# A change to a kernel

A Trainium2 kernel in raw Bass. Each change is traced through the code before it is run; then its result is given, and at the end why.

## The inputs

From the reference program:

~~~python
D_MODEL = 1024
BATCH = 1
SEQ = 512
DEPTH = 2
CHUNK = 64
N_MIXERS = 4
Q_BLOCK = 128
EPS = 1e-6
SUBLN_EPS = 1e-5
NEG = -1e30
N_BUCKETS = 32
MAX_DISTANCE = 128
N_ATT_HEADS = 8
DA_HEADS = N_ATT_HEADS
DA_DIM = D_MODEL // (2 * DA_HEADS)
DA_VDIM = 2 * DA_DIM
CONV_WIDTH = 31
SA_HEADS = N_ATT_HEADS
SA_DIM = D_MODEL // SA_HEADS
SA_LATENT = 256
IDX_HEADS = 8
IDX_DIM = 64
TOPK_MAX = 256
SA_QBLOCK = 64
SA_IN = D_MODEL + SA_LATENT + IDX_HEADS * IDX_DIM + IDX_DIM + IDX_HEADS
SG_CHUNK = 128
SG_WIDTH = 2 * D_MODEL
SG_GROUPS = 8
FFN_DIM = 2816
FFN_CONV = 3
kernel_name = "hybrid_streaming_interleaved_trunk"
~~~

The reference program's inputs, by name, type and shape:

~~~text
x: float32 [1, 512, 1024]
c: float32 [1, 1024]
rel_table: float32 [32, 8]
ada_w: float32 [2, 1024, 6144]
ada_b: float32 [2, 6144]
norm_g: float32 [2, 2, 1024]
final_g: float32 [1024]
da_w_in: float32 [1, 1024, 3072]
da_lam: float32 [1, 4, 64]
da_subln_g: float32 [1, 128]
da_w_out: float32 [1, 1024, 1024]
cv_w_pw1: float32 [1, 1024, 2048]
cv_b_pw1: float32 [1, 2048]
cv_w_dw: float32 [1, 31, 1024]
cv_b_dw: float32 [1, 1024]
cv_ln_g: float32 [1, 1024]
cv_ln_b: float32 [1, 1024]
cv_w_pw2: float32 [1, 1024, 1024]
cv_b_pw2: float32 [1, 1024]
sa_w_in: float32 [0, 1024, 1864]
sa_kv_g: float32 [0, 256]
sa_w_uk: float32 [0, 256, 8, 128]
sa_w_uv: float32 [0, 256, 8, 128]
sa_w_out: float32 [0, 1024, 1024]
sg_w_in: float32 [0, 1024, 4096]
sg_b_in: float32 [0, 4096]
sg_ln_g: float32 [0, 2048]
sg_ln_b: float32 [0, 2048]
sg_w_s: float32 [0, 8, 128, 128]
sg_b_s: float32 [0, 8, 128]
sg_w_out: float32 [0, 2048, 1024]
sg_b_out: float32 [0, 1024]
ff_w_up: float32 [2, 1024, 5632]
ff_w_dw: float32 [2, 3, 5632]
ff_b_dw: float32 [2, 5632]
ff_w_down: float32 [2, 2816, 1024]
~~~

## The kernel

This version passes the check below. Parts that the changes do not touch are left out, as marked.

~~~python
from contextlib import ExitStack
from math import exp
import numpy as np
import concourse.bass as bass
from concourse import mybir
F32 = mybir.dt.float32
F32R = mybir.dt.float32r
ALU = mybir.AluOpType
ACT = mybir.ActivationFunctionType
P = 128
D = 1024
S = 512
DK = D // P
HEADS = 8
HD = D // (2 * HEADS)
QT = S // P
CHUNK = 64
FF = 2816
FM = FF // P
# ... lines 20 to 30 left out
TRI = (0, 1, 3, 6, 10)
PARAMS = {}
PARAM_COLS = 0
for _name, _n in (("c", DK), ("ada_b", 96), ("norm_g", 32), ("final_g", DK), ("subln_g", 1),
                  ("b_pw1", 16), ("b_dw", 8), ("ln_g", 8), ("ln_b", 8), ("b_pw2", 8),
                  ("w_dw", 8 * TAPS), ("ff", 2 * FM * 8)):
    PARAMS[_name] = PARAM_COLS
    PARAM_COLS += _n
class Phase:
    def __init__(self, group, tile, per_group, groups):
        self.group, self.tile, self.per_group, self.groups = group, tile, per_group, groups
        self.bodies = groups // 2
    def chunks(self, j):
        return DOWN_K[j] if self in (DOWN0, DOWN1) else DK
# ... lines 45 to 48 left out
UP0 = OUT.after(2, FM)
DOWN0 = UP0.after(3, DK)
PW1 = DOWN0.after(2, DK)
PW2 = PW1.after(2, DK // 2)
UP1 = PW2.after(2, FM)
DOWN1 = UP1.after(3, DK)
HEAD_FROM_2 = Phase(2, 6, 3, HEADS - 2)
PW1_FROM_2 = Phase(PW1.group + 2, PW1.tile + 4, 2, DK - 2)
LATE0 = 4 + 8 * HEADS
# ... lines 58 to 64 stand in the diff
HI_AT = (0, 2 * DK, 3 * DK, 5 * DK)
POOL_TAPS, PE_TAPS = 7, 5
MORE_PE_TAPS = {6: 2, 7: 5}
def pe_taps_of(t):
    return PE_TAPS + MORE_PE_TAPS.get(t, 0)
PRODS = POOL_TAPS
SHIFT_TILES = 3
class Count:
# ... lines 73 to 81 left out
    def now(self, back=0):
        v = self.start + self.n - back
        return v + self.i * self.step if self.step else v
    def end_loop(self, bodies):
        assert self.n == self.step, (self.n, self.step)
        self.start += bodies * self.step
        self.step, self.i, self.n = 0, 0, 0
def trunk(nc, w_tiles, ada_w, params, x_in, consts, table, lam, scratch, out):
    with ExitStack() as ctx:
        cursor = [(nc.sbuf_base + 63) // 64 * 64]
        def at(name, shape, dtype, offset):
            return nc.alloc_sbuf_tensor_at(name, shape, dtype, offset=offset)
        offset_of = {}
        def sb(name, shape, dtype=F32):
            t = at(name, shape, dtype, cursor[0])
            offset_of[name] = cursor[0]
            cursor[0] += (4 * int(np.prod(shape[1:])) + 63) // 64 * 64
            return t
        def sem(name):
            return ctx.enter_context(nc.semaphore(name))
        x = sb("x", [P, DK, S])
        prm = sb("prm", [P, PARAM_COLS])
        mod = sb("mod", [P, 96])
        gain = sb("gain", [P, 4, DK])
        small = sb("small", [P, 64])
        cact = sb("cact", [P, DK])
# ... lines 108 to 113 stand in the diff
        h_base = cursor[0]
        h_hi = sb("h_hi", [P, DK, S], F32R)
        h_lo = sb("h_lo", [P, DK, S], F32R)
        pad_g = sb("pad_g", [P, S + 2])
        pad_v = sb("pad_v", [P, S + 2])
        tmp0 = sb("tmp0", [P, S])
        tmp1 = sb("tmp1", [P, S])
        rms = sb("rms", [P, S])
# ... lines 122 to 132 stand in the diff
        for n in ("q_hi", "q_lo", "k_hi", "k_lo"):
            qk[n] = sb(n, [P, 2, S], F32R)
        q_hi, q_lo, k_hi, k_lo = (qk[n] for n in ("q_hi", "q_lo", "k_hi", "k_lo"))
        v_t = sb("v_t", [P, S])
        v_hi = sb("v_hi", [P, QT, P], F32R)
        v_lo = sb("v_lo", [P, QT, P], F32R)
        bias = sb("bias", [P, HEADS, S])
# ... lines 140 to 143 left out
        o_base = cursor[0]
        o_t = sb("o_t", [P, HEADS, S])
        assert cursor[0] <= end
        acc = at("acc", [P, S], F32, offset_of["pad_g"])
        o_sq = at("o_sq", [P, S], F32, offset_of["pad_v"])
        tables = at("tables", [P, RELS_PAD + 2 * P], F32, o_base)
# ... lines 150 to 152 left out
        v_even = at("v_even", [P, S], F32, offset_of["v_hi"])
        v_odd = at("v_odd", [P, S], F32, offset_of["v_lo"])
        tab = at("tab", [N_BUCKETS, HEADS], F32, o_at)
        rel_rows = at("rel_rows", [HEADS, RELS_PAD], F32, o_at + 64)
        lam_t = at("lam_t", [P, 4, HD], F32, o_at + 64 + 4 * RELS_PAD)
        lam_p = at("lam_p", [P, 2, HD], F32, o_at + 64 + 4 * RELS_PAD + 16 * HD)
        first_sums = ((acc[:], v_t[:]), (v_even[:], v_odd[:]))
        ada_first = at("ada_first", [P, 4, 2, S], F32, qk_base)
        a_lo_at = offset_of["a_lo"]
# ... lines 162 to 168 stand in the diff
        acc_p = sb("acc_p", [P, 2, S])
        prod = sb("prod", [P, PRODS, S])
        sig = sb("sig", [P, S])
        diag = sb("diag", [P, 2, pe_taps_of(DK - 1), P])
        delta = sb("delta", [P, S])
        rstd = sb("rstd", [P, S])
        dev_sq = sb("dev_sq", [P, DK, S])
        assert cursor[0] <= end
        psum = ctx.enter_context(nc.psum_tensor("psum", [P, 8, S], F32))
        SC, PT, OB = 3, 5, 7
        first_turns = (tmp0[:], tmp1[:], pad_v[:, 2:S + 2])
        WARM = 3
        def turn(n, m):
            return psum[:, 4 + m % 3] if n else first_turns[m % 3]
        ACC_B, ACC_A, TAPS_PE, SHIFT_AT = 4, 5, 6, 7
        SUM_AT, SQ_AT = 0, 1
        DELTA_AT, RSTD_AT, SILU_AT = 4, 5, 6
# ... lines 186 to 191 left out
        ada_late_landed = [sem(f"ada_late_landed{n}") for n in range(4)]
# ... lines 193 to 215 left out
        ada_mm = sem("ada_mm")
        q_done, k_done, sc_done, pt_done = sem("q_done"), sem("k_done"), sem("sc_done"), sem("pt_done")
        o_done, ms_done, ysum_mm, dsq_mm = sem("o_done"), sem("ms_done"), sem("ysum_mm"), sem("dsq_mm")
        dve_step = sem("dve_step")
        dve_setup = sem("dve_setup")
        ada_used = sem("ada_used")
        sq_added = sem("sq_added")
        t_ready, h_ready = sem("t_ready"), sem("h_ready")
        sc_read = sem("sc_read")
# ... lines 225 to 233 left out
        def col(name, n=0):
            if isinstance(n, int):
                return prm[:, PARAMS[name] + n:PARAMS[name] + n + 1]
            return prm[:, bass.ds(n + PARAMS[name], 1)]
        def mcol(n):
            return mod[:, n:n + 1] if isinstance(n, int) else mod[:, bass.ds(n, 1)]
        def tile_of(t, n):
            return t[:, n, :] if isinstance(n, int) else t[:, bass.ds(n, 1), :].rearrange("p o s -> p (o s)")
        def f(t):
            return t.bitcast(F32)
        def lin(i, base, step):
            return base + step * i if isinstance(i, int) else i * step + base
        def piece(t, n):
            return t[n] if isinstance(n, int) else t[bass.ds(n, 1)].rearrange("o p n -> p (o n)")
# ... lines 248 to 252 left out
        def slot_of(ph, i, l):
            pg = ph.per_group
            if ph is OUT and isinstance(i, int) and i == 1 and l < 2:
                return 2 + 3 * l
            return 3 * (l // pg) + l % pg
        def z_of(i, mp):
            w = P * (i + 1)
            at_ = 2 * P * TRI[i] + mp * w
            return z[:, at_:at_ + w]
# ... lines 262 to 265 left out
        def _(sp):
            sp.dma_start(prm[:], params).then_inc(params_in, 16)
            for p in range(4):
                sp.dma_start(ada_first[:, p].rearrange("p k n -> p (k n)"), ada_w[p]).then_inc(ada_first_landed[p], 16)
                sp.dma_start(x[:, 2 * p:2 * p + 2], x_in[:, 2 * p:2 * p + 2]).then_inc(x_landed[p], 16)
                if p == 0:
                    sp.dma_start(tables[:], consts[:, 0:RELS_PAD + 2 * P]).then_inc(consts_in, 16)
            def load_tile(ph, i, l):
                pg = ph.per_group
                if not (isinstance(i, int) and ph.tile + 2 * pg * i + l < 2):
                    sp.wait_ge(lo_done, lin(i, ph.tile + l - 1, 2 * pg))
                words = ph.chunks(l % pg) * P
                buf = (ph.tile + l) % 2
                sp.dma_start(w_raw[:, buf].rearrange("p k n -> p (k n)")[:, 0:words],
                             piece(w_tiles, lin(i, ph.tile + l, 2 * pg))[:, 0:words]).then_inc(raw_landed[buf], 16)
            for p in range(4, 16):
# ... lines 282 to 284 left out
                sp.wait_ge(ada_used, 2 * (p - 3))
                sp.dma_start(ada_first[:, p % 4].rearrange("p k n -> p (k n)"), ada_w[p])\
# ... lines 287 to 289 left out
            def load_ada(it, c, n):
                if not (isinstance(it, int) and it == 0 and c == 0 and n < 2):
                    sp.wait_ge(ada_used, lin(it, 2 * (16 + 4 * c + n - 1), 16))
                sp.dma_start(ada_buf[:, n % 2].rearrange("p k n -> p (k n)"), piece(ada_w, lin(it, 16 + 4 * c + n, 8)))\
                  .then_inc(ada_landed[n % 2], 16)
            with sp.Fori(0, 3) as it:
# ... lines 296 to 301 left out
                for n in range(4):
                    if n < 2:
                        load_tile(OUT, 0, 2 * c + n)
                    load_ada(3, c, n)
            for l in range(4):
                load_tile(OUT, 1, l)
            def load_mid(i, n):
# ... lines 309 to 318 stand in the diff
            with sp.Fori(1, MID + 1) as i:
                for c in range(2):
                    for l in (2 * c, 2 * c + 1):
                        load_tile(UP0, i, l)
                    for n in (2 * c, 2 * c + 1):
                        load_mid(i - 1, n)
            with sp.Fori(MID + 1, UP0.bodies) as i:
                for l in range(4):
                    load_tile(UP0, i, l)
            for l in range(6):
                load_tile(DOWN0, 0, l)
            sp.wait_ge(used, DOWN0.group)
# ... lines 331 to 341 stand in the diff
            for ph in (PW2, UP1, DOWN1):
                with sp.Fori(0, ph.bodies) as i:
                    for l in range(2 * ph.per_group):
                        load_tile(ph, i, l)
            for m in range(DK):
                sp.wait_ge(t_ready, 4 * DK + m + 1)
                sp.dma_start(out[:, m], x[:, m]).then_inc(store, 16)
            sp.wait_ge(store, 16 * DK)
        @block.gpsimd
        def _(pool):
            nc.gpsimd.memset(ones[:], 1.0).then_inc(ones_ready, 1)
# ... lines 353 to 358 left out
            def conv_part(i, c):
# ... lines 360 to 362 left out
                nc.gpsimd.tensor_tensor(acc_p[:, c], prod[:, b % PRODS], prod[:, (b + 1) % PRODS],
                                        ALU.add).then_inc(pool_conv, 2)
                for n in range(2, POOL_TAPS):
                    pool.wait_ge(prod_ready, lin(i, b + n + 1, 2 * POOL_TAPS))
                    pool.wait_ge(pool_conv, lin(i, b + n, 2 * POOL_TAPS))
                    nc.gpsimd.tensor_tensor(acc_p[:, c], acc_p[:, c], prod[:, (b + n) % PRODS],
                                            ALU.add).then_inc(pool_conv, 1)
            def bias_copy(g, par):
                nc.gpsimd.tensor_copy(tmps[par][:], tile_of(bias, g)).then_inc(bias_ready, 1)
# ... lines 372 to 374 left out
            for h in range(HEADS):
                pool.wait_ge(pt_read, 3 + h)
                nc.gpsimd.tensor_tensor(bias[:, h, S - P:S], bias[:, h, S - P:S], mask, ALU.add)\
# ... lines 378 to 382 left out
            with pool.Fori(0, 3) as it:
                for c in range(2):
                    for j in range(3):
                        lo_tile(HEAD_FROM_2, it, 3 * c + j)
                    pool.wait_ge(sc_read, lin(it, SC0 + 8 * (c + 1), 16))
                    bias_copy(lin(it, c + 2, 2), c)
            for i in range(OUT.bodies):
                for l in range(4):
                    lo_tile(OUT, i, l)
            for ph in (UP0, DOWN0):
                with pool.Fori(0, ph.bodies) as i:
# ... lines 394 to 397 left out
            with pool.Fori(0, PW1.bodies - 1) as i:
# ... lines 399 to 402 left out
            for c in range(2):
                for l in (2 * c, 2 * c + 1):
                    lo_tile(PW2, 0, l)
                conv_part(PW1.bodies - 1, c)
# ... lines 407 to 412 left out
            for ph in (UP1, DOWN1):
                with pool.Fori(0, ph.bodies) as i:
# ... lines 415 to 417 left out
        def _(act):
# ... lines 419 to 422 left out
            nc.scalar.activation(cact[:], prm[:, PARAMS["c"]:PARAMS["c"] + DK], ACT.Silu).then_inc(act_setup, 1)
# ... lines 424 to 442 left out
            def load_table(function):
                nc.scalar.activation(sm(TABLE), ones[:, 0:1], function)
# ... lines 445 to 457 left out
            def hi_of_h(n, m):
                act.wait_ge(t_ready, 8 * n + m + 1)
                nc.scalar.activation(h_hi[:, m], turn(n, m), ACT.Identity,
                                     bias=mod[:, SHIFT[n] + m:SHIFT[n] + m + 1]).then_inc(h_hi_ready, 1)
# ... lines 462 to 502 left out
            def attend_act(it, c, splits, next_qk, highs=False):
                def exp_of(i, mp):
                    act.wait_ge(sc_read, lin(it, SC0 + 8 * c + 2 * i + mp + 1, 16))
# ... lines 506 to 553 left out
                nc.scalar.activation(tile_of(o_t, lin(it, c, 2)), psum[:, OB], ACT.Copy).then_inc(o_copied, 1)
# ... lines 555 to 558 left out
                for m in range(EARLY if isinstance(it, int) and c == 0 else 0):
# ... lines 560 to 567 left out
            with act.Fori(0, 3) as it:
# ... lines 569 to 573 left out
            def squares(i, c, base, per_group):
                for j in range(per_group):
# ... lines 576 to 578 left out
                    nc.scalar.activation(tmps[n % 2][:], tile_of(x, lin(i, n, 2 * per_group)),
                                         ACT.Square).then_inc(sq_ready, 1)
            def residual_phase(ph, then, base, per_group):
                if ph.bodies == 2:
# ... lines 583 to 586 left out
                else:
                    with act.Fori(0, ph.bodies - 1) as i:
# ... lines 589 to 591 left out
                for c in range(2):
                    if c:
                        load_table(ACT.Ln)
                    squares(ph.bodies - 1, c, base, per_group)
                    if then and c == 0:
                        split_group(then, 0, 0)
            def up_phase(ph, then, layer):
                def group(i, c, nxt):
                    w = [col("ff", lin(i, 8 * (FM * layer + c) + n, 16)) for n in range(8)]
                    m = lin(i, c, 2)
                    act.wait_ge(used, lin(i, ph.group + c + 1, 2))
                    if not (isinstance(i, int) and i == 0):
                        act.wait_ge(act_ready, lin(i, FM * layer + c - 1, 2))
# ... lines 605 to 610 left out
                    act.wait_ge(conv_g, lin(i, FM * layer + c + 1, 2))
                    nc.scalar.activation(psum[:, 2 * c], taps_g[c], ACT.Silu).then_inc(silu_done, 1)
                    split_tile(nxt[0], nxt[1], nxt[0].per_group * nxt[2] + 1)
                    act.wait_ge(gated, lin(i, FM * layer + c + 1, 2))
                    nc.scalar.activation(tile_of(a_hi, m), psum[:, 2 * c], ACT.Copy).then_inc(a_hi_done, 1)
# ... lines 616 to 620 left out
                with act.Fori(1, ph.bodies - 1) as i:
# ... lines 622 to 624 left out
                for c in range(2):
                    group(ph.bodies - 1, c, (then, 0, c))
            residual_phase(OUT, UP0, 0, 2)
            norm_act(1, UP0)
            up_phase(UP0, DOWN0, 0)
            residual_phase(DOWN0, PW1, DK, 1)
            norm_act(2, PW1)
            def conv_group(i, c, nxt, beside=()):
                act.wait_ge(used, lin(i, PW1.group + c + 1, 2))
                if not (isinstance(i, int) and i == 0 and c == 0):
# ... lines 635 to 638 left out
                if not (isinstance(i, int) and i == 0):
                    act.wait_ge(taps_mm, lin(i, c - 1, 2))
                for n in range(pe_taps_of(2 * i + c) if isinstance(i, int) else PE_TAPS):
# ... lines 642 to 645 left out
                for n in range(POOL_TAPS):
                    b = POOL_TAPS * c + n
                    if not (isinstance(i, int) and i == 0 and b < PRODS):
# ... lines 649 to 661 left out
            with act.Fori(1, PW1.bodies - 1) as i:
# ... lines 663 to 672 left out
            conv_group(PW1.bodies - 1, 0, (PW2, 0, 0))
            for n in range(1, 4):
                dev_square(n)
            conv_group(PW1.bodies - 1, 1, (PW2, 0, 1), [lambda n=n: dev_square(n) for n in range(4, DK - 1)])
# ... lines 677 to 685 left out
            for m in range(DK):
                at_ = psum[:, SILU_AT + m % 2]
# ... lines 688 to 690 left out
                nc.scalar.activation(at_, y[:, m], ACT.Silu, bias=col("ln_b", m)).then_inc(ln_silu, 1)
                act.wait_ge(ln_silu, m + 1)
                nc.scalar.activation(h_hi[:, m], at_, ACT.Copy).then_inc(h_hi_ready, 1)
# ... lines 694 to 696 left out
            residual_phase(DOWN1, None, 3 * DK, 1)
            norm_act(4)
        @block.tensor
        def _(pe):
            def mm3(dst, slot, k, rhs_hi, rhs_lo, first, last):
                nc.tensor.matmul(dst, w_hi[:, slot, k], rhs_hi, start=first, stop=False)
                nc.tensor.matmul(dst, w_hi[:, slot, k], rhs_lo, start=False, stop=False)
# ... lines 704 to 713 stand in the diff
            nc.tensor.matmul(psum[0:HEADS, PT, :], tab[:], onehot[:, 0:S], start=True, stop=True).then_inc(pt_done, 1)
            nc.tensor.matmul(psum[0:HEADS, PT + 1, 0:RELS_PAD - S], tab[:], onehot[:, S:RELS_PAD],
                             start=True, stop=True).then_inc(pt_done, 1)
            def square_sum(n, last):
                first = DK * (n + 1) - last
                pe.wait_ge(sq_added, first)
                nc.tensor.matmul(psum[:, OB], ones[:], rms[:], start=True, stop=False)
                for m in range(DK - last, DK):
                    pe.wait_ge(sq_ready, DK * n + m + 1)
                    nc.tensor.matmul(psum[:, OB], ones[:], tmps[m % 2][:], start=False,
                                     stop=(m == DK - 1)).then_inc(sq_added, 1)
            def keep_warm(n):
                with pe.Fori(0, n):
                    nc.tensor.matmul(psum[:, WARM, 0:P], ones[:], ones[:], start=True, stop=True)
            def first_ada(ch):
                pe.wait_ge(ada_used, 8 * (ch + 1))
                if ch >= 2:
                    pe.wait_ge(sc_read, ch - 1)
                ada_product(SC + ch % 2, *first_sums[ch % 2])
# ... lines 733 to 738 left out
            for m in range(DK):
                pe.wait_ge(sq_ready, m + 1)
                nc.tensor.matmul(psum[:, OB], ones[:], tmps[m % 2][:], start=(m == 0),
# ... lines 742 to 744 left out
            def head_products(it, c, steps, base=0):
# ... lines 746 to 749 left out
                if not (isinstance(it, int) and it == 0 and base + c == 0):
                    pe.wait_ge(qk_lo, lin(it, 2 * (c + base), 4))
                for k in range(DK):
                    if isinstance(it, int) and it == 0 and base + c == 0:
# ... lines 754 to 763 left out
                if not (isinstance(it, int) and it == 0 and base + c == 0):
# ... lines 765 to 771 left out
            def attention_steps(it, c):
                def scores(i):
# ... lines 774 to 776 left out
                    for mp in range(2):
                        pe.wait_ge(sc_read, lin(it, SC0 + 8 * c + 2 * i + mp - 1, 16))
# ... lines 779 to 787 left out
                def turn_v():
                    pe.wait_ge(v_copied, lin(it, c + 1, 2))
                    entry_free(0)
                    for j in range(QT):
                        last = nc.tensor.transpose(psum[:, PT, P * j:P * (j + 1)], v_t[:, P * j:P * (j + 1)], ident[:])
                    last.then_inc(pt_done, 1)
                def turn_p(i):
                    pe.wait_ge(p_ready, lin(it, 4 * c + i + 1, 8))
                    entry_free(1 + i)
                    for j in range(i + 1):
                        last = nc.tensor.transpose(psum[:, PT + (i + 1) % 2, P * j:P * (j + 1)],
                                                   z_of(i, 0)[:, P * j:P * (j + 1)], ident[:])
                    last.then_inc(pt_done, 1)
                def output():
                    pe.wait_ge(pt_read, lin(it, PT0 + 6 * c + 5, 12))
                    pe.wait_ge(ms_read, lin(it, c + 1, 2))
                    for j in range(QT):
# ... lines 805 to 807 left out
                        last = nc.tensor.matmul(dst, v_lo[:, j], pt_hi[:, j, P * j:S], start=False, stop=(j == QT - 1))
                    last.then_inc(o_done, 1)
                def ada():
                    pe.wait_ge(ada_used, lin(it, 8 * (CH0 + c + 1), 16))
                    entry_free(5)
                    ada_product(PT + 1, acc[:])
                def mean_square():
                    pe.wait_ge(o_squared, lin(it, c + 1, 2))
                    nc.tensor.matmul(psum[:, OB], ones[:], o_sq[:], start=True, stop=True).then_inc(ms_done, 1)
# ... lines 817 to 821 left out
            with pe.Fori(0, 3) as it:
# ... lines 823 to 825 left out
            def out_chunk(c, k):
# ... lines 827 to 829 left out
                for j in range(2):
                    last = mm3(psum[:, 2 * c + j], 3 * c + j, k, h_hi[:, k], h_lo[:, k], k == 0, k == DK - 1)
                if k == DK - 1:
                    last.then_inc(used, 1)
# ... lines 834 to 836 left out
            for gap, steps in sorted(attention_steps(3, 1).items()):
                for step in steps if gap != 14 else ():
                    step()
                for c, k in chunks[gap]:
                    if (c, k) == (1, 0):
                        pe.wait_ge(sc_read, SC0 + 8 * HEADS)
# ... lines 843 to 846 left out
            def pair(ph, i, c, ready=None, beside=()):
                weights_ready(ph, i, c, 2)
                for k in range(DK):
                    if ready is not None:
                        pe.wait_ge(h_ready, ready + k + 1)
                    for j in range(2):
                        last = mm3(psum[:, 2 * c + j], slot_of(ph, i, 2 * c + j), k, h_hi[:, k], h_lo[:, k],
# ... lines 854 to 857 left out
                last.then_inc(used, 1)
            def pairs(ph, ready, bank_sem, bank_at, bank_step):
# ... lines 860 to 862 left out
                if ph.bodies == 2:
# ... lines 864 to 867 left out
                with pe.Fori(1, ph.bodies) as i:
# ... lines 869 to 871 left out
            def down(ph, layer):
                def group(i, c):
                    weights_ready(ph, i, c, 3)
                    n = 0
                    for j in range(3):
                        for k in range(DOWN_K[j]):
                            if isinstance(i, int) and i == 0 and c == 0:
                                pe.wait_ge(act_ready, FM * layer + n + 1)
                            last = mm3(psum[:, 2 * c], 3 * c + j, k, a_hi[:, n], a_lo[:, n], n == 0, n == FM - 1)
                            n += 1
                    last.then_inc(used, 1)
                for c in range(2):
                    pe.wait_ge(act_ready, FM * (layer + 1) - 1 + c)
# ... lines 885 to 888 left out
            keep_warm(18)
            def late_ada(total, first, n):
                pe.wait_ge(ada_used, lin(n, 8 * (first + 1), 8))
                pe.wait_ge(sc_read, lin(n, LATE0 + first - MID_CH, 1))
                ada_product(4, total[:])
# ... lines 894 to 898 left out
            with pe.Fori(1, MID + 1) as i:
                up0_pair(i, 0)
                late_ada(acc_mid, MID_CH, i - 1)
                up0_pair(i, 1)
            with pe.Fori(MID + 1, UP0.bodies) as i:
                for c in range(2):
                    up0_pair(i, c)
            group = down(DOWN0, 0)
            with pe.Fori(1, DOWN0.bodies) as i:
# ... lines 908 to 918 stand in the diff
                if t:
                    pe.wait_ge(y_ready, t + 2)
                for n in range(pe_taps_of(t)):
                    tap = POOL_TAPS + n
                    last = nc.tensor.matmul(psum[:, TAPS_PE], diag[:, t % 2, n], u_pad[:, t % 2, tap:tap + S],
                                            start=(n == 0), stop=(n == pe_taps_of(t) - 1))
                last.then_inc(taps_mm, 1)
            def shift_sum(m):
                pe.wait_ge(y_ready, m + 3)
                last = nc.tensor.matmul(psum[:, SHIFT_AT], ones[:], y[:, m], start=(m == 0),
                                        stop=(m == SHIFT_TILES - 1))
                if m == SHIFT_TILES - 1:
                    last.then_inc(ysum_mm, 1)
            def dev_sums(n):
# ... lines 933 to 937 left out
                if m >= SHIFT_TILES:
                    last = nc.tensor.matmul(psum[:, SUM_AT], ones[:], y[:, m], start=(n == 0), stop=(n == DK - 1))
                if n == DK - 1:
                    last.then_inc(ysum_mm, 1)
                pe.wait_ge(devsq_ready, n + 1)
                pe.wait_ge(shift_ready, 1)
                nc.tensor.matmul(psum[:, SQ_AT], ones[:], dev_sq[:, n], start=(n == 0),
                                 stop=(n == DK - 1)).then_inc(dsq_mm, 1)
            for t in range(DK):
# ... lines 947 to 952 stand in the diff
            pe.wait_ge(u_ready, DK - 1)
            for n in range(4):
                dev_sums(n)
            pe_taps(DK - 1)
            for n in range(4, DK):
                dev_sums(n)
            keep_warm(24)
            pairs(PW2, 4 * DK, x_done, 2 * DK, 2)
            square_sum(3, 2)
            keep_warm(18)
            pairs(UP1, 5 * DK, act_ready, FM, 1)
            group = down(DOWN1, 1)
            with pe.Fori(1, DOWN1.bodies) as i:
# ... lines 966 to 970 left out
        def _(dve):
# ... lines 972 to 975 left out
            def lambda_sums():
# ... lines 977 to 979 left out
                dve.wait_ge(dve_step, own.now())
                V.reduce_sum(sm(LSUM, 2), lam_p[:], mybir.AxisListType.X).then_inc(dve_setup, 1)
                V.tensor_scalar(sm(SUB_G), col("subln_g"), 1.0 - LAMBDA_INIT, None, ALU.mult).then_inc(o_normed, 1)
            def add_squares(n, buf):
                dve.wait_ge(sq_ready, n)
                V.tensor_tensor(rms[:], rms[:], tmps[buf][:], ALU.add).then_inc(sq_added, 1)
            dve.wait_ge(dve_step, own.now())
            def ada_part(buf, k, total, first_at):
                scalar = cact[:, k:k + 1]
                if k == 0:
                    V.tensor_scalar(total, buf, scalar, None, ALU.mult).then_inc(ada_used, 1)
                else:
                    dve.wait_ge(ada_used, first_at)
                    V.scalar_tensor_tensor(out=total, in0=buf, scalar=scalar, in1=total,
                                           op0=ALU.mult, op1=ALU.add).then_inc(ada_used, 1)
            def first_chunk(ch):
                for n in range(4):
                    p = 4 * ch + n
                    dve.wait_ge(ada_first_landed[p % 4], 16 * (p // 4 + 1))
                    for kk in range(2):
                        k, total = 2 * n + kk, first_sums[ch % 2][kk]
                        if k == 0 and ch >= 2:
                            dve.wait_ge(ada_mm, ch - 1)
                        if n == 0:
                            V.tensor_scalar(total, ada_first[:, p % 4, kk], cact[:, k:k + 1], None, ALU.mult)\
                             .then_inc(ada_used, 1)
                        else:
                            dve.wait_ge(ada_used, 2 * p + kk - 1)
                            V.scalar_tensor_tensor(out=total, in0=ada_first[:, p % 4, kk], scalar=cact[:, k:k + 1],
                                                   in1=total, op0=ALU.mult, op1=ALU.add).then_inc(ada_used, 1)
            def first_out(ch):
                to = FIRST_AT[ch]
                dve.wait_ge(ada_mm, ch + 1)
                V.tensor_tensor(mod[:, to:to + 4], psum[:, SC + ch % 2, 0:4],
                                prm[:, PARAMS["ada_b"] + to:PARAMS["ada_b"] + to + 4], ALU.add).then_inc(sc_read, 1)
            def gain_of(n, lo, hi):
                s, g = SHIFT[n] + DK, PARAMS["norm_g"] + DK * n
                V.tensor_scalar(gain[:, n, lo:hi], mod[:, s + lo:s + hi], 1.0, None, ALU.add)\
                 .then_inc(dve_step, own.tick())
                dve.wait_ge(dve_step, own.now())
                V.tensor_tensor(gain[:, n, lo:hi], gain[:, n, lo:hi], prm[:, g + lo:g + hi], ALU.mult)\
                 .then_inc(dve_step, own.tick())
                dve.wait_ge(dve_step, own.now())
            def norm_tiles(n, lo, hi):
                for m in range(lo, hi + 1):
                    if m < hi:
                        if m >= 3:
                            dve.wait_ge(h_ready, HI_AT[n] + m - 2)
                        V.scalar_tensor_tensor(out=turn(n, m), in0=x[:, m], scalar=gain[:, n, m:m + 1],
# ... lines 1029 to 1034 stand in the diff
                                               in1=f(h_hi[:, m - 1]), op0=ALU.add, op1=ALU.subtract)\
                         .then_inc(h_ready, 1)
            dve.wait_ge(act_setup, 1)
            first_chunk(0)
            lambda_sums()
            first_chunk(1)
            first_chunk(2)
            first_out(0)
            first_out(1)
            dve.wait_ge(sc_read, 2)
# ... lines 1045 to 1050 left out
            dve.wait_ge(sc_read, 4)
# ... lines 1052 to 1055 left out
            dve.wait_ge(dve_step, own.now())
            V.tensor_scalar(sm(NEG_LAM), sm(NEG_LAM), -LAMBDA_INIT, None, ALU.add).then_inc(dve_step, own.tick())
            def norm(n):
                if n < 4:
                    gain_of(n, 0, DK)
                dve.wait_ge(rms_ready, n + 1)
                if n < 4:
                    norm_tiles(n, 0, DK)
                    return
                for m in range(DK):
                    V.scalar_tensor_tensor(out=x[:, m], in0=x[:, m], scalar=col("final_g", m),
                                           in1=psum[:, OB], op0=ALU.mult, op1=ALU.mult).then_inc(t_ready, 1)
# ... lines 1068 to 1074 left out
            def logits(it, c, i):
# ... lines 1076 to 1079 left out
                for mp in range(2):
                    w = P * (i + 1)
                    V.tensor_tensor_reduce(z_of(i, mp), psum[:, SC + mp, 0:w],
                                           tmps[c % 2][:, S - w:S], -1.0, HUGE, ALU.add, ALU.min,
                                           sm(NM + 2 * i + mp)).then_inc(sc_read, 1)
# ... lines 1085 to 1087 left out
            def attend(it, c, next_qk, lows=False):
                def mix(i):
                    dve.wait_ge(exps, lin(it, 8 * c + 2 * i + 2, 16))
                    V.reciprocal(sm(RS + 2 * i, 2), sm(SM + 2 * i, 2)).then_inc(dve_step, own.tick())
                    dve.wait_ge(dve_step, own.now())
# ... lines 1093 to 1095 left out
                    dve.wait_ge(dve_step, own.now())
                    V.scalar_tensor_tensor(out=z_of(i, 0), in0=z_of(i, 0), scalar=sm(RS + 2 * i), in1=e1,
                                           op0=ALU.mult, op1=ALU.add).then_inc(p_ready, 1)
# ... lines 1099 to 1104 left out
                def ada(n):
                    dve.wait_ge(ada_landed[n % 2], lin(it, 16 * (2 * c + n // 2 + 1), 64))
                    for kk in range(2):
                        ada_part(ada_buf[:, n % 2, kk], 2 * n + kk, acc[:],
                                 lin(it, 8 * (CH0 + c) + 2 * n + kk, 16))
# ... lines 1110 to 1138 left out
                def rest_of_ada():
                    ada(3)
                    dve.wait_ge(ada_mm, lin(it, CH0 + c + 1, 2))
                    ch4 = lin(it, 4 * (CH0 + c), 8)
                    to = mod[:, ch4:ch4 + 4] if isinstance(it, int) else mod[:, bass.ds(ch4, 4)]
                    b4 = lin(it, PARAMS["ada_b"] + 4 * (CH0 + c), 8)
                    ab = prm[:, b4:b4 + 4] if isinstance(it, int) else prm[:, bass.ds(b4, 4)]
                    V.tensor_tensor(to, psum[:, PT + 1, 0:4], ab, ALU.add).then_inc(pt_read, 1)
# ... lines 1147 to 1150 left out
                for m in range(EARLY if isinstance(it, int) and c == 0 else 0):
# ... lines 1152 to 1154 left out
                o_g = tile_of(o_t, lin(it, c, 2))
# ... lines 1156 to 1162 left out
            with dve.Fori(0, 3) as it:
# ... lines 1164 to 1169 left out
            def clear_sum(n):
                dve.wait_ge(t_ready, DK * n)
                V.memset(rms[:], 0.0).then_inc(dve_step, own.tick())
                dve.wait_ge(dve_step, own.now())
# ... lines 1174 to 1178 left out
            def residual(i, c, ph, base, per_group, gate, last=False):
                dve.wait_ge(used, lin(i, ph.group + c + 1, 2))
                for j in range(per_group):
                    n = per_group * c + j
                    xt = tile_of(x, lin(i, n, 2 * per_group))
                    V.scalar_tensor_tensor(out=xt, in0=psum[:, 2 * c + j], scalar=mcol(lin(i, gate + n, 2 * per_group)),
                                           in1=xt, op0=ALU.mult, op1=ALU.add).then_inc(x_done, 1)
                if not last:
                    add_group(i, c, base, per_group)
            def ada_piece(buf, total, n, first_at):
                for kk in range(2):
                    ada_part(buf[:, kk], 2 * n + kk, total[:], first_at + (2 * n + kk))
            def mid_pieces(i, c):
# ... lines 1192 to 1204 stand in the diff
                    g, v = taps_g[c], taps_v[c]
                    dve.wait_ge(pad_ready, lin(i, 2 * (FM * layer + c) + 1, 4))
                    V.scalar_tensor_tensor(out=g[:, 1:S], in0=psum[:, 2 * c, 0:S - 1], scalar=w[1], in1=g[:, 1:S],
                                           op0=ALU.mult, op1=ALU.add).then_inc(dve_step, own.tick())
                    dve.wait_ge(pad_ready, lin(i, 2 * (FM * layer + c) + 2, 4))
                    V.scalar_tensor_tensor(out=v[:, 1:S], in0=psum[:, 2 * c + 1, 0:S - 1], scalar=w[5],
                                           in1=v[:, 1:S], op0=ALU.mult, op1=ALU.add).then_inc(dve_step, own.tick())
                    dve.wait_ge(dve_step, own.now(back=1))
                    V.scalar_tensor_tensor(out=g[:, 2:S], in0=psum[:, 2 * c, 0:S - 2], scalar=w[0], in1=g[:, 2:S],
                                           op0=ALU.mult, op1=ALU.add).then_inc(conv_g, 1)
                    dve.wait_ge(dve_step, own.now())
                    V.scalar_tensor_tensor(out=v[:, 2:S], in0=psum[:, 2 * c + 1, 0:S - 2], scalar=w[4],
                                           in1=v[:, 2:S], op0=ALU.mult, op1=ALU.add).then_inc(taps_done, 1)
                    dve.wait_ge(silu_done, lin(i, FM * layer + c + 1, 2))
                    dve.wait_ge(taps_done, lin(i, FM * layer + c + 1, 2))
                    V.tensor_tensor(psum[:, 2 * c], psum[:, 2 * c], v, ALU.mult).then_inc(gated, 1)
                    dve.wait_ge(a_hi_done, lin(i, FM * layer + c + 1, 2))
                    m = lin(i, c, 2)
                    V.tensor_tensor(tile_of(a_lo, m), psum[:, 2 * c], f(tile_of(a_hi, m)), ALU.subtract)\
                     .then_inc(act_ready, 1)
                if layer == 0:
                    group(0, 0)
                    mid_pieces(0, 0)
                    group(0, 1)
                    mid_pieces(0, 1)
                    own.loop(4)
# ... lines 1231 to 1243 stand in the diff
                with dve.Fori(first, FM // 2) as i:
                    own.body(i - first)
                    for c in range(2):
                        group(i, c)
                own.end_loop(FM // 2 - first)
            clear_sum(1)
            for i in range(OUT.bodies):
                for c in range(2):
                    residual(i, c, OUT, 0, 2, GATE[0], last=2 * i + c == 3)
# ... lines 1253 to 1274 stand in the diff
                V.memset(u_pad[:, c, 0:TAPS - 1], 0.0).then_inc(y_ready, 1)
            dve.wait_ge(y_ready, 2)
            def first_merge(t):
                dve.wait_ge(pool_conv, POOL_TAPS * (t + 1))
                dve.wait_ge(dve_step, own.now())
                V.tensor_tensor(y[:, t], psum[:, ACC_A], acc_p[:, t % 2], ALU.add).then_inc(dve_step, own.tick())
            def second_merge(t, back):
                dve.wait_ge(dve_step, own.now(back=back))
                V.tensor_tensor(y[:, t], psum[:, ACC_B], y[:, t], ALU.add).then_inc(dve_step, own.tick())
            def last_merge(t, back):
                dve.wait_ge(taps_mm, t + 1)
                dve.wait_ge(dve_step, own.now(back=back))
                V.tensor_tensor(y[:, t], psum[:, TAPS_PE], y[:, t], ALU.add).then_inc(y_ready, 1)
            def conv(t):
# ... lines 1289 to 1291 left out
                V.scalar_tensor_tensor(out=u_pad[:, c, TAPS - 1:], in0=psum[:, 2 * c], scalar=col("b_pw1", t),
                                       in1=sig[:], op0=ALU.add, op1=ALU.mult).then_inc(u_ready, 1)
# ... lines 1294 to 1297 left out
                if t:
                    dve.wait_ge(dve_step, own.now(back=1))
# ... lines 1300 to 1314 left out
                for n in range(TAPS - 3, POOL_TAPS + pe_taps_of(t) - 1, -1):
                    total = psum[:, ACC_A if n % 2 == 0 else ACC_B]
                    dve.wait_ge(dve_step, own.now(back=1))
                    V.scalar_tensor_tensor(out=total, in0=u_pad[:, c, n:n + S], scalar=w[n], in1=total,
                                           op0=ALU.mult, op1=ALU.add).then_inc(dve_step, own.tick())
# ... lines 1320 to 1335 left out
            dve.wait_ge(dve_step, own.now())
# ... lines 1337 to 1342 left out
            dve.wait_ge(dve_step, own.now())
# ... lines 1344 to 1354 left out
            for i in range(PW2.bodies):
                for c in range(2):
                    residual(i, c, PW2, 2 * DK, 2, GATE[2], last=2 * i + c == 3)
            norm(3)
            up(1)
            clear_sum(4)
            with dve.Fori(0, DOWN1.bodies - 1) as i:
                for c in range(2):
                    residual(i, c, DOWN1, 3 * DK, 1, GATE[3])
            for c in range(2):
                residual(DOWN1.bodies - 1, c, DOWN1, 3 * DK, 1, GATE[3], last=c == 1)
            norm(4)
# ... lines 1367 to 1380 left out
def kernel(**inputs):
# ... lines 1382 to 1390 left out
    def down_tiles(w):
        t = np.zeros((DK, 3, P, D), np.float32)
        whole = tiles(w, list(range(DK)))
        at = 0
        for j, k in enumerate(DOWN_K):
            t[:, j, :, 0:k * P] = whole[:, :, at:at + k * P]
            at += k * P
        return t.reshape(3 * DK, P, D)
    pairs = lambda n: [m + n * j for m in range(n) for j in range(2)]
    w_tiles = np.concatenate([
        tiles(a["da_w_in"][0], [m + HEADS * j for m in range(HEADS) for j in range(3)]),
        tiles(a["da_w_out"][0], list(range(DK))),
        tiles(a["ff_w_up"][0], pairs(FM)), down_tiles(a["ff_w_down"][0]),
        tiles(a["cv_w_pw1"][0], pairs(DK)), tiles(a["cv_w_pw2"][0], list(range(DK))),
        tiles(a["ff_w_up"][1], pairs(FM)), down_tiles(a["ff_w_down"][1])])
    ada = a["ada_w"].reshape(2, 4, 2, P, 12, S).transpose(0, 4, 1, 3, 2, 5).reshape(24, 4, P, 2 * S)
    ada = ada[[n // 4 for n in FIRST_AT] + list(range(4, 24))].reshape(96, P, 2 * S)
    dw, b = a["ff_w_dw"].reshape(2, 3, 2, FM, P), a["ff_b_dw"].reshape(2, 1, 2, FM, P)
    ff = np.concatenate([dw, b], axis=1).transpose(4, 0, 3, 2, 1)
    w_dw = a["cv_w_dw"][0].reshape(TAPS, DK, P).transpose(2, 1, 0)
    params = np.concatenate([columns(a[n]) if n != "w_dw" else w_dw.reshape(P, -1) for n in (
        "c", "ada_b", "norm_g", "final_g", "da_subln_g", "cv_b_pw1", "cv_b_dw", "cv_ln_g", "cv_ln_b",
        "cv_b_pw2", "w_dw")] + [ff.reshape(P, -1)], axis=1)
    assert params.shape == (P, PARAM_COLS)
    arrays = {
        "w_tiles": w_tiles, "ada_w": ada, "params": params,
# ... lines 1417 to 1426 left out
~~~

## The check

Each version is built for the chip and then run in the instruction-level simulator with its race detector on. The run must end, and the outputs must be finite and agree with the reference within bounds. A version can fail by a data race, a semaphore race, a deadlock, NaN or inf, wrong values, a read of memory that it has not written, or a refusal by the build. The simulator fills memory that was never written with NaN and refuses most reads of bytes that still belong to an earlier tile. The race detector takes semaphore waits and drains, with what follows from them, as order. Queue order serves between TensorE's matmuls and transposes, except in the row-tile case below; on another engine it does not order a compute instruction's write after an earlier compute instruction's read, whatever the distance. It also counts as data races, when nothing orders them, two engines on one PSUM bank and 32-partition quadrant, reads included; two matmuls from different row tiles of one tiling mode into one bank and quadrant; and two Pool instructions in which different Q7 cores both read or both write the same 16 partitions, the cores being counted from each operand's start partition. A wait on an engine's compute instruction covers its earlier compute instructions. Most reads of SBUF or PSUM bytes last written under another tensor's name are refused, padding included.

## Change 1, to the kernel above

~~~diff
--- before.py
+++ after.py
@@ -58,7 +58,8 @@
 SQ_ORDER = (4, 5, 0, 1, 2, 3, 6, 7)
 EARLY = 4
 FIRST_AT = (0, DK, DK // 2, DK + DK // 2)
-MID = 8
+MID = 4
+LATE = 8
 MID_CH, LATE_CH = 12, 12 + MID
 SHIFT = (0, 24, 48, 72)
 GATE = (16, 40, 64, 88)
@@ -108,6 +109,10 @@
         gated_bias = sb("gated_bias", [P, DK])
         ident = sb("ident", [P, P])
         ones = sb("ones", [P, P])
+        big = cursor[0]
+        a_hi = sb("a_hi", [P, FM, S], F32R)
+        a_lo = sb("a_lo", [P, FM, S], F32R)
+        end = cursor[0]
         w_raw = sb("w_raw", [P, 2, DK, P])
         w_hi = sb("w_hi", [P, 6, DK, P], F32R)
         w_lo = sb("w_lo", [P, 6, DK, P], F32R)
@@ -122,11 +127,7 @@
         tmps = (tmp0, tmp1)
         taps_g = (tmp0[:], pad_g[:, 2:S + 2])
         taps_v = (tmp1[:], pad_v[:, 2:S + 2])
-        big = cursor[0]
-        a_hi = sb("a_hi", [P, FM, S], F32R)
-        a_lo = sb("a_lo", [P, FM, S], F32R)
         assert cursor[0] <= nc.sbuf_usable_end, (cursor[0], nc.sbuf_usable_end)
-        end = cursor[0]
         cursor[0] = big
         qk = {}
         qk_base = cursor[0]
@@ -162,7 +163,7 @@
         ada_mid = at("ada_mid", [P, 2, 2, S], F32, a_lo_at + 4 * S * 2 * MID)
         acc_mid = at("acc_mid", [P, S], F32, a_lo_at + 4 * S * (2 * MID + 4))
         ada_late = at("ada_late", [P, 4, 2, S], F32, h_base)
-        acc_late = at("acc_late", [P, S], F32, h_base + 4 * 2 * S * 4)
+        acc_late = at("acc_late", [P, LATE, S], F32, h_base + 4 * 2 * S * 4)
         cursor[0] = big
         u_pad = sb("u_pad", [P, 2, TAPS - 1 + S])
         y = sb("y", [P, DK, S])
@@ -309,10 +310,10 @@
                 sp.wait_ge(ada_used, lin(i, 2 * (4 * MID_CH + n - 1), 8))
                 sp.dma_start(ada_mid[:, n % 2].rearrange("p k n -> p (k n)"), piece(ada_w, lin(i, 4 * MID_CH + n, 4)))\
                   .then_inc(ada_mid_landed[n % 2], 16)
-            def load_late(i, n):
-                sp.wait_ge(ada_used, lin(i, 2 * (4 * LATE_CH + n - 3), 8))
-                sp.dma_start(ada_late[:, n].rearrange("p k n -> p (k n)"), piece(ada_w, lin(i, 4 * LATE_CH + n, 4)))\
-                  .then_inc(ada_late_landed[n], 16)
+            def load_late(i, q):
+                sp.wait_ge(ada_used, lin(i, 2 * (4 * LATE_CH + q - 3), 16))
+                sp.dma_start(ada_late[:, q % 4].rearrange("p k n -> p (k n)"), piece(ada_w, lin(i, 4 * LATE_CH + q, 8)))\
+                  .then_inc(ada_late_landed[q % 4], 16)
             for l in range(4):
                 load_tile(UP0, 0, l)
             sp.wait_ge(h_ready, 2 * DK)
@@ -331,11 +332,12 @@
             with sp.Fori(1, DOWN0.bodies) as i:
                 for l in range(6):
                     load_tile(DOWN0, i, l)
-                    if l < 4:
-                        load_late(i - 1, l)
+                    for q in ((0, 1), (2, 3), (), (4, 5), (6, 7), ())[l]:
+                        load_late(i - 1, q)
             for l in range(4):
                 load_tile(PW1, 0, l)
-                load_late(DOWN0.bodies - 1, l)
+                for q in (2 * l, 2 * l + 1):
+                    load_late(DOWN0.bodies - 1, q)
             with sp.Fori(1, PW1.bodies) as i:
                 for l in range(4):
                     load_tile(PW1, i, l)
@@ -704,10 +706,10 @@
                 return nc.tensor.matmul(dst, w_lo[:, slot, k], rhs_hi, start=False, stop=last)
             def weights_ready(ph, i, c, tiles):
                 pe.wait_ge(lo_done, lin(i, ph.tile + ph.per_group * c + tiles, 2 * ph.per_group))
-            def ada_product(bank, *totals):
-                for j in range(4):
+            def ada_product(bank, *totals, at_=0):
+                for j in range(at_, at_ + 4):
                     for n, total in enumerate(totals):
-                        last = nc.tensor.matmul(psum[:, bank, j:j + 1], total[:, P * j:P * (j + 1)], ones[:, 0:1],
+                        last = nc.tensor.matmul(psum[:, bank, j:j + 1], total[:, P * (j - at_):P * (j - at_ + 1)], ones[:, 0:1],
                                                 start=(n == 0), stop=(n == len(totals) - 1))
                 last.then_inc(ada_mm, 1)
             pe.wait_ge(consts_in, 64)
@@ -908,11 +910,13 @@
                 for c in range(2):
                     pe.wait_ge(x_done, lin(i, DK + c - 1, 2))
                     group(i, c)
-                    if c == 0:
-                        late_ada(acc_late, LATE_CH, i - 1)
-            late_ada(acc_late, LATE_CH, DOWN0.bodies - 1)
+            def last_ada(q):
+                pe.wait_ge(ada_used, 8 * (LATE_CH + q + 1))
+                ada_product(WARM, acc_late[:, q], at_=4 * q)
+            last_ada(0)
             square_sum(2, 1)
-            keep_warm(18)
+            for q in range(1, LATE):
+                last_ada(q)
             def pe_taps(t):
                 pe.wait_ge(diag_ready, sum(pe_taps_of(n) for n in range(t + 1)))
                 pe.wait_ge(u_ready, t + 1)
@@ -947,6 +951,8 @@
                 beside = [lambda t=t: pe_taps(t - 1)] if t else []
                 if 2 <= t < 2 + SHIFT_TILES:
                     beside.append(lambda t=t: shift_sum(t - 2))
+                if t == 1:
+                    pe.wait_ge(sc_read, LATE0 + MID + 1)
                 if t >= 2:
                     pe.wait_ge(u_ready, t - 1)
                 pair(PW1, t // 2, t % 2, 3 * DK if t < 2 else None, beside)
@@ -1029,6 +1035,8 @@
                                                in1=psum[:, OB] if n else rms[:],
                                                op0=ALU.mult, op1=ALU.mult).then_inc(t_ready, 1)
                     if m > lo:
+                        if n == 2:
+                            dve.wait_ge(ada_mm, LATE_CH + m)
                         dve.wait_ge(h_hi_ready, HI_AT[n] + m)
                         V.scalar_tensor_tensor(out=h_lo[:, m - 1], in0=turn(n, m - 1),
                                                scalar=mod[:, SHIFT[n] + m - 1:SHIFT[n] + m],
@@ -1192,13 +1200,19 @@
                 for n in (2 * c, 2 * c + 1):
                     dve.wait_ge(ada_mid_landed[n % 2], lin(i, 16 * (c + 1), 32))
                     ada_piece(ada_mid[:, n % 2], acc_mid, n, lin(i, 8 * MID_CH, 8))
-            def late_out(first, n):
-                dve.wait_ge(ada_mm, lin(n, first + 1, 1))
-                c4 = lin(n, 4 * first, 4)
+            def mid_out(n):
+                dve.wait_ge(ada_mm, lin(n, MID_CH + 1, 1))
+                c4 = lin(n, 4 * MID_CH, 4)
                 to = mod[:, c4:c4 + 4] if isinstance(n, int) else mod[:, bass.ds(c4, 4)]
-                b4 = lin(n, PARAMS["ada_b"] + 4 * first, 4)
+                b4 = lin(n, PARAMS["ada_b"] + 4 * MID_CH, 4)
                 ab = prm[:, b4:b4 + 4] if isinstance(n, int) else prm[:, bass.ds(b4, 4)]
                 V.tensor_tensor(to, psum[:, 4, 0:4], ab, ALU.add).then_inc(sc_read, 1)
+            def late_out():
+                dve.wait_ge(ada_mm, LATE_CH + LATE)
+                first, b = 4 * LATE_CH, PARAMS["ada_b"] + 4 * LATE_CH
+                V.tensor_tensor(mod[:, first:first + 4 * LATE], psum[:, WARM, 0:4 * LATE], prm[:, b:b + 4 * LATE],
+                                ALU.add).then_inc(sc_read, 1)
+                dve.wait_ge(sc_read, LATE0 + MID + 1)
             def up(layer):
                 def group(i, c):
                     w = [col("ff", lin(i, 8 * (FM * layer + c) + n, 16)) for n in range(8)]
@@ -1231,13 +1245,13 @@
                     with dve.Fori(1, MID) as i:
                         own.body(i - 1)
                         group(i, 0)
-                        late_out(MID_CH, i - 1)
+                        mid_out(i - 1)
                         mid_pieces(i, 0)
                         group(i, 1)
                         mid_pieces(i, 1)
                     own.end_loop(MID - 1)
                     group(MID, 0)
-                    late_out(MID_CH, MID - 1)
+                    mid_out(MID - 1)
                     group(MID, 1)
                 first = MID + 1 if layer == 0 else 0
                 own.loop(4)
@@ -1253,22 +1267,25 @@
             norm(1)
             up(0)
             clear_sum(2)
-            def down0(i, first):
-                residual(i, 0, DOWN0, DK, 1, GATE[1])
-                if not first:
-                    late_out(LATE_CH, i - 1)
-                for n in range(4):
-                    dve.wait_ge(ada_late_landed[n], lin(i, 16, 16))
-                    ada_piece(ada_late[:, n], acc_late, n, lin(i, 8 * LATE_CH, 8))
-                residual(i, 1, DOWN0, DK, 1, GATE[1], last=isinstance(i, int) and i == DOWN0.bodies - 1)
-            down0(0, True)
-            with dve.Fori(1, DOWN0.bodies - 1) as i:
-                down0(i, False)
-            down0(DOWN0.bodies - 1, False)
-            late_out(LATE_CH, DOWN0.bodies - 1)
+            def late_pieces(i, c):
+                for q in range(4 * c, 4 * c + 4):
+                    dve.wait_ge(ada_late_landed[q % 4], lin(i, 16 * (c + 1), 32))
+                    for kk in range(2):
+                        k = 2 * (q % 4) + kk
+                        ada_part(ada_late[:, q % 4, kk], k, tile_of(acc_late, lin(i, c, 2)),
+                                 lin(i, 8 * (LATE_CH + c) + k, 16))
+            def down0(i):
+                for c in range(2):
+                    late_pieces(i, c)
+                    residual(i, c, DOWN0, DK, 1, GATE[1], last=isinstance(i, int) and i == DOWN0.bodies - 1 and c == 1)
+            with dve.Fori(0, DOWN0.bodies - 1) as i:
+                down0(i)
+            down0(DOWN0.bodies - 1)
+            norm(2)
+            late_out()
             V.tensor_tensor(gated_bias[:], mod[:, GATE[2]:GATE[2] + DK],
                             prm[:, PARAMS["b_pw2"]:PARAMS["b_pw2"] + DK], ALU.mult).then_inc(dve_step, own.tick())
-            norm(2)
+            dve.wait_ge(dve_step, own.now())
             for m in range(DK):
                 V.tensor_scalar(x[:, m], x[:, m], gated_bias[:, m:m + 1], None, ALU.add).then_inc(dve_step, own.tick())
             for c in range(2):
~~~

### Trace

1. Hunks in order.
- Constants: `MID` goes from 8 to 4, and `LATE = 8` is added, so `LATE_CH` becomes 16.
- SBUF: `big`, `a_hi`, `a_lo` and `end` move ahead of `w_raw`.
- `acc_late` becomes `[P, LATE, S]`, after `ada_late` on `h_base`.
- SP: `load_late(i, q)` moves eight pieces per DOWN0 body, on new waits.
- PE: `ada_product` gains `at_`; `last_ada(q)` writes bank `WARM` = 3. The `late_ada` calls of DOWN0 and one `keep_warm(18)` go. `t == 1` waits on `sc_read`.
- DVE: `norm_tiles` waits on `ada_mm` for `n == 2`; `mid_out` and a single `late_out` replace the old function; `down0` is rewritten; `norm(2)` moves before `late_out`.

2. Coverage of `mod`. Chunk ch fills columns 4ch to 4ch+3, except that the first four chunks go where `FIRST_AT` puts them, together columns 0 to 15. First and attention chunks 0–11 give 0–47, mid 12–15 give 48–63, late 16–23 give 64–95. Does `norm(2)` now run before its inputs exist? Its shift is 48–55 and its scale 56–63, both from `mid_out`. Only `GATE[2]` = 64 and norm 3 need late columns, and `late_out` precedes `gated_bias`.

3. Layout. `a_hi` plus `a_lo` take 90112 bytes before and after, `end` still follows `a_lo`, and the same allocations precede the final assert. Overlays start at `big` as before. The sum does not change. Definitions at lines 140–143 and 150–152 are left out.

4. `ada_mid` moves to `a_lo` rows 8–11, `acc_mid` to row 12. Could these hit attention buffers still being read? SP has `sp.wait_ge(h_ready, 2 * DK)` first, the end of norm 1. DVE reached norm 1 through `used` of OUT, later than the attention matmuls, and `h_ready` covers earlier DVE work. On the other side, UP0 body 4 writes `a_lo` rows 8 and 9 in `group(MID, ·)`, after `mid_pieces(3, 1)`; DVE waits on its own `dve_step` in between. Row 12 belongs to body 6, after `mid_out(3)`, which waited on `ada_mm` 16.

5. Mid counts. SP loads i−1 = 0..3, PE runs `late_ada` n = 0..3, and DVE does pieces 0 outside, 1..3 in the loop, `mid_out(3)` after. `first` is 5, so bodies 5..10 remain. `ada_used` ends at 128, `ada_mm` at 16 and `sc_read` at LATE0+4 = 72. These agree.

6. Late loads. Piece (i, q) waits on `ada_used` ≥ 2(61+q)+16i, which means piece 64+8i+q−4 is consumed: for all but i=0, q 0–3, the previous user of buffer `q % 4`. For i=0, q=0 that is 122, already met. For q=4 it is 130: piece q=0 done. For i=3, q=7 it is 184, piece 91 done. DVE waits for `lin(i, 16 * (c + 1), 32)`: 16, 32 in body 0 and 112, 128 in body 3. One DMA per buffer is in flight, since the next is issued only after consumption; the Trainium skill's DMA page warns about shared counts with two in flight, which does not arise. The index ends at 64+24+7 = 95.

7. Accumulation. `first_at` is 8(16+c)+k+16i, exactly the earlier `ada_used` count: body 0, c=0, k=1 waits for 129; body 3, c=1, k=7 for 191. Each row 2i+c starts with a whole-row `tensor_scalar` at k=0, so nothing unwritten is read.

8. Overlay on h. `ada_late` is 16384 bytes, all of `h_hi`; `acc_late` is 8 × 2048, all of `h_lo`. Can DMA or DVE write while UP0 matmuls read h? SP waits on `used` ≥ `DOWN0.group` first, and DVE's first write follows a landed piece. Later, ACT overwrites `h_hi[m]` after `t_ready`, which follows every DVE read of `ada_late`. DVE overwrites `h_lo[m-1]`, row m−1, after `ada_mm` ≥ 16+m; `last_ada(m-1)` raises it to exactly that. Row 7 waits for 24.

9. Deadlock, start. DVE `late_pieces(0, 0)` needs q 0–3, issued after tiles (1,0) and (1,1). Those wait for splits of DOWN0's first six tiles, which `up_phase` gives as `(then, 0, c)`. Tile (1,2) needs a split behind group (0,0), which PE runs without DVE's late work. Pieces q 4–7 follow tiles (1,3) and (1,4), needing splits of (1,0)'s tiles only. `squares(0, 0)` needs only `residual(0, 0)`, fed by q 0–3. The loop body of `residual_phase` is left out.

10. Middle and end. Body 1's q 0–3 need tile (2,1), hence the split of group (1,1), which needs group (0,1) used and at most `residual(0, 1)`: earlier than `late_pieces(1, 0)`. At the end, PW1 tiles 0 and 1 wait for DOWN0 splits and carry q 0–3; `squares(3, 0)` then lets `split_group(then, 0, 0)` free tiles 2 and 3 with q 4–7. No cycle appears.

11. Bank 3. DOWN0 uses banks 0 and 2. The last readers of bank 3 in UP0 are ordered by `act_ready`, with ACT's share under DVE's `pad_ready` waits. `last_ada(q)` writes columns 4q..4q+3 with `start` and `stop` true; by the Trainium skill's PSUM page, start clears bits of the bank, not data, so earlier columns survive. Does something overwrite them before `late_out`? PW1 t=0 uses banks 0 and 1; t=1 writes bank 3 only after `sc_read` ≥ LATE0+MID+1 = 73. `late_out` makes it 73. The `keep_warm(18)` that would have hit columns 0–127 is removed.

12. PE order. `last_ada(0)` needs 136; `last_ada(7)` needs 192, issued before `residual(3, 1)`. DVE in `norm(2)` waits only on ACT and on these products. `late_out` waits on 24, before PW1. At t=1 PE needs `late_out`, which needs nothing from PW1.

13. Tail. `late_out` waits on its own `sc_read` before `gated_bias` reads `mod`. Does the in-place add to `x` race with norm 2's reads? `dve.wait_ge(dve_step, own.now())` covers `gated_bias` and everything earlier. Bank 4, last read by `mid_out`, is rewritten by `turn(2, 0)` after `gain_of`'s waits.

14. `down0` in `Fori(0, 3)` uses a symbolic i from 0, as DOWN1 does; `last` is true only at i=3, c=1. `acc_late` through `tile_of` gives `[P, S]`, a legal SBUF operand for DVE; PE takes constant rows.

15. No fault was found. The riskiest new access is `h_lo` written over `acc_late`, closed by `dve.wait_ge(ada_mm, LATE_CH + m)`; next is bank 3, closed by the wait at `t == 1`. Left-out lines (the ACT split order, overlay offsets) keep some doubt. The version is expected to pass.

Verdict before the run: it passes the check (chance of passing: 86 in 100).

### Result

The version passed the check. It also gave the right result on a Trainium2 chip.

## Why change 1 passed

A near version deadlocked:

~~~text
DeadlockException: Deadlock detected!
simulate(): machine quiescent with 6 timeline(s) still parked — deadlock:
  Core 0: DVE waits for SP, SP waits for PL, PL waits for ACT, ACT waits for DVE.
  The program has branches, so an instruction said to be still to come may never run.
  Core 0: DVE is stuck at I-7021 (RegisterAlu, just before kernel.py:999): ada_late_landed3 (Sem119) is 0 and must be >= 16. SP I-560 (DMACopy, kernel.py:315) would add 16, but comes 4 instructions after I-7955, where SP is stuck; 3 more instructions would add to it.
[cut]
~~~

From that version to this one:

~~~diff
--- before.py
+++ after.py
@@ -333,5 +333,5 @@
                 for l in range(6):
                     load_tile(DOWN0, i, l)
-                    for q in ((0, 1), (2,), (3,), (4, 5), (6,), (7,))[l]:
+                    for q in ((0, 1), (2, 3), (), (4, 5), (6, 7), ())[l]:
                         load_late(i - 1, q)
             for l in range(4):
~~~

The easiest place to break is the order of late pieces against weight tiles on SP's queue. In `down0`, `late_pieces(i, 0)` needs pieces 0 to 3 before `residual(i, 0, ...)`.

The table `((0, 1), (2, 3), (), (4, 5), (6, 7), ())[l]` issues all four after tiles 0 and 1 of the next body. Those two tiles need only the low halves of body 0's tiles 4 and 5, by `sp.wait_ge(lo_done, lin(i, ph.tile + l - 1, 2 * pg))`. Tile 2 needs the low half of that next body's own tile 0.

The near version put piece 3 after tile 2. Its message shows the cycle: DVE waits for `ada_late_landed3`, 0 against 16; SP's load stands 4 instructions beyond where SP is stuck; SP waits for PL, PL for ACT, ACT for DVE. The printed part of the message does not name SP's or ACT's awaited semaphore. Likely SP sits at tile 2 of body 1, and ACT in `squares(0, 0, ...)`, which needs the residual that DVE holds back.

Pieces 4 to 7 follow tiles 3 and 4, which need low halves of tiles 1 and 2. Those can come once the first residual is done. The rule, from code and message: a piece must not queue behind a tile whose load waits for a split that needs that piece's result.

The trace in hindsight. Step 9 decided it: pieces 0 to 3 follow tiles (1,0) and (1,1), and the residual is "fed by q 0–3". Its closure is partial. For tile (1,2) it says "a split behind group (0,0), which PE runs without DVE's late work", but leaves out ACT: in the near run that split likely waits behind DVE.

Step 12 is false in "DVE in `norm(2)` waits only on ACT and on these products": DVE also waits on its own counters, by `dve.wait_ge(h_ready, HI_AT[n] + m - 2)` and `gain_of`'s `dve_step` waits.

Step 2 is false in "Only `GATE[2]` = 64 and norm 3 need late columns": `GATE[3]` = 88, read by DOWN1's residual, lies in the late columns 64–95 too. That read comes after `late_out`, so nothing breaks.

Step 4 is false in calling `sp.wait_ge(h_ready, 2 * DK)` "the end of norm 1". `HI_AT[1]` = `2 * DK` is the count from which norm 1 starts, by `dve.wait_ge(h_ready, HI_AT[n] + m - 2)`, and norm 1 ends at `3 * DK`. The wait therefore does not place the loads after norm 1.

Steps 3, 9 and 10 rested partly on left-out lines (overlay offsets, `residual_phase`, ACT's splits). The pass settles those doubts for this version; the chip run was right as well.

To carry over. When loads are moved between weight tiles on one DMA queue, trace each tile's wait through the splitting engines, and check that no load the consumer needs first stands behind a tile whose load waits for a split that waits for that consumer.
